# A change to a kernel

A Trainium2 kernel in raw Bass. Each change is traced through the code before it is run; then its result is given, and at the end why.

## The inputs

From the reference program:

~~~python
D_MODEL = 1024
BATCH = 1
SEQ = 512
DEPTH = 1
HEAD_DIM = 64
GRID_W = 64
NA_HEADS = 8
NA_KH = 8
NA_KW = 16
DIL_CONFIGS = ((128, 1), (512, 4), (2048, 16))
DIL_HEADS_PER_GROUP = 4
DIL_HEADS = DIL_HEADS_PER_GROUP * len(DIL_CONFIGS)
DIL_QBLOCK = 64
ROT_DIM = HEAD_DIM // 4
ROPE_THETA = 500000.0
D_FF = -(-8 * D_MODEL // (3 * 256)) * 256
EPS = 1e-6
NEG_INF = -1e30
WA = NA_HEADS * HEAD_DIM
WB = DIL_HEADS * HEAD_DIM
WB_OUT = DIL_HEADS_PER_GROUP * HEAD_DIM
W_IN = 3 * WA + 3 * WB + 2 * D_MODEL
f32 = jnp.float32
DEPTH_2 = 2
CTX_LEN = 256
N_MIXERS = 2
NORM_EPS = 1e-6
ATTN_HEADS = 16
ATTN_KV_HEADS = 4
HEAD_DIM_2 = D_MODEL // ATTN_HEADS
ATTN_GROUP = ATTN_HEADS // ATTN_KV_HEADS
Q_WIDTH = ATTN_HEADS * HEAD_DIM_2
KV_WIDTH = ATTN_KV_HEADS * HEAD_DIM_2
QKV_WIDTH = Q_WIDTH + 2 * KV_WIDTH
AXIS_DIM = HEAD_DIM_2 // 2
ROPE_THETA_2 = 10000.0
Q_BLOCK = 128
HGRN_WIDTH = D_MODEL
HGRN_EXPAND = 128
HGRN_HEADS = HGRN_WIDTH // HGRN_EXPAND
HGRN_DK = HGRN_EXPAND
def setup_inputs(seed=0):
    out = dict(first_inputs(seed))
    for name, value in second_inputs(seed + 1).items():
        if name != "x":
            out[name + "_2"] = value
    return out
def setup_inputs(seed=0):
    import zlib
    import numpy as np
    out = dict(_drawn_inputs(seed))
    spreads = {}
    factors = {'b_ada': 3.108,
     'g_norm1': 8.0,
     'g_norm2': 3.509,
     'b_gate': 8.0,
     'g_qa': 8.0,
     'g_ka': 8.0,
     'g_qb': 8.0,
     'g_kb': 8.0,
     'rpb': 8.0,
     'ctx_2': 4.189,
     'norm_mix_w_2': 3.746,
     'norm_ffn_w_2': 2.685,
     'attn_q_norm_2': 8.0,
     'attn_k_norm_2': 8.0,
     'hgrn_out_norm_2': 24.217}
    for name, (base, spread) in spreads.items():
        noise = np.random.default_rng([zlib.crc32(name.encode()), seed]).standard_normal(out[name].shape)
        drawn = base * np.exp(spread * noise) if base else spread * noise
        out[name] = __import__('jax').numpy.asarray(drawn.astype(out[name].dtype))
    for name, factor in factors.items():
        out[name] = (out[name] * factor).astype(out[name].dtype)
    return out
~~~

## The kernel

This version passes the check below. Parts that the changes do not touch are left out, as marked.

~~~python
from collections import namedtuple
from contextlib import ExitStack
import numpy as np
import concourse.bass as bass
from concourse import mybir
F32 = mybir.dt.float32
F32R = mybir.dt.float32r
BF16 = mybir.dt.bfloat16
U8 = mybir.dt.uint8
ALU = mybir.AluOpType
ACT = mybir.ActivationFunctionType
AX = mybir.AxisListType
NT = 512
NC = 256
TT = NT + NC
# ... lines 16 to 20 left out
USZ = 1024
FT = 22
EPS = 1e-6
def shape_constants():
# ... lines 25 to 75 left out
    reset = np.ones((128, TT), np.float32)
# ... lines 77 to 88 left out
def seg(a, n):
    return ((a, n),)
def ktiles(t0, n):
    return tuple(seg(128 * t, 128) for t in range(t0, t0 + n))
def flat(toks):
    for t in toks:
        if isinstance(t, list):
# ... lines 96 to 98 left out
def frozen(x):
    return type(x)(map(frozen, x)) if type(x) in (list, tuple) else x
class Cell:
    def __init__(self, ap, free=()):
        self.ap, self.rdy, self.free, self.busy = ap, [], list(free), False
class Ring:
    def __init__(self, aps, free=()):
        self.cells = [Cell(a, free) for a in aps]
# ... lines 107 to 115 left out
class Stats:
    def __init__(self, T, W):
        self.T, self.cell, self.f, self.tok, self.late, self.apart = T, W["r"].next(), W["f"], [], [], []
        self.split, self.bank = 6, None
class Part:
    def __init__(self, c0, T, x, x_rdy, h):
        self.c0, self.T, self.x, self.x_rdy, self.h = c0, T, x, [list(t) for t in x_rdy], h
        self.h_rdy = [[] for _ in x]
class Hid:
    def __init__(self, hi, lo, free):
        self.hi, self.lo, self.rdy, self.free = hi, lo, [], list(free)
# ... lines 127 to 132 left out
Square = namedtuple("Square", "x out acc n t_x t_free t_acc first on t_add")
# ... lines 134 to 137 left out
Coef = namedtuple("Coef", "out scale gain t_mod")
# ... lines 139 to 141 left out
HNorm = namedtuple("HNorm", "sq bank n r src dst dview rview gain t_sq t_bank t_mm t_rfree t_ln t_rs t_dfree t_done")
# ... lines 143 to 176 left out
HOutB = namedtuple("HOutB", "o f r sg gain t_in t_nrm t_sg t_mul")
HOutC = namedtuple("HOutC", "f hi lo t_in t_free t_hi t_lo")
Final = namedtuple("Final", "x gain r t_in t_done")
# ... lines 180 to 190 left out
def build_program(nc, t_in, out):
# ... lines 192 to 202 left out
    def dma(queue, dst, src, *waits, name=None):
# ... lines 204 to 207 left out
        put(Dma(queue, dst, src, list(waits), name))
# ... lines 209 to 213 left out
        at = base[0]
        base[0] += (n * size + 31) // 32 * 32
        return place(name, [128, n], dt, at), at
    XL, _ = fixed("XL", 8 * NT)
    XC, XC_at = fixed("XC", 8 * NC)
    HLh, _ = fixed("HLh", 8 * NT, F32R)
    HLl, _ = fixed("HLl", 8 * NT, F32R)
    HCh, HCh_at = fixed("HCh", 8 * NC, F32R)
    HCl, HCl_at = fixed("HCl", 8 * NC, F32R)
# ... lines 223 to 226 left out
    CONST, _ = fixed("CONST", 640)
    COL, _ = fixed("COL", NCOLS)
    MOD1, _ = fixed("MOD1", 48)
    MOD2, _ = fixed("MOD2", 96)
    MOD3, _ = fixed("MOD3", 96)
    COEF, _ = fixed("COEF", 48)
    SMALL, _ = fixed("SMALL", 16)
    ROPE, _ = fixed("ROPE", 1024)
    LBS, _ = fixed("LBS", 40)
    AR = base[0]
# ... lines 237 to 240 left out
    banks = [Cell(PS[:, 512 * i:512 * i + 512]) for i in range(8)]
    scores = Ring([PS[:, 0:768], PS[:, 1024:1792]])
    free_banks = [4, 5, 6, 7]
    def take():
        return banks[free_banks.pop(0)]
    def give(b, *tok):
        b.free = list(flat(tok))
# ... lines 248 to 282 left out
    def getada(src, m, cell):
# ... lines 284 to 287 left out
        u.t_free, u.at = list(cell.free), cell.at
# ... lines 289 to 294 left out
        at, p = [], 0
# ... lines 296 to 307 left out
        at.sort(key=lambda q: q[0])
# ... lines 309 to 323 left out
        at, rings = AR, {}
# ... lines 325 to 335 left out
    def after(key):
        while key not in emitted:
            yield "wait"
# ... lines 339 to 342 left out
    def weave(*pairs):
        left = [[g, w, 0.0, False] for g, w in pairs]
        now = 0.0
        while left:
            known = len(emitted)
            for p in sorted(left, key=lambda q: q[2]):
                before = work[0]
                got = next(p[0], "end")
                if got == "wait":
# ... lines 352 to 355 left out
                now = p[2] = (max(now, p[2]) if p[3] else p[2]) + (work[0] - before + 1) / (p[1][0] if type(p[1]) is list else p[1])
# ... lines 357 to 361 left out
        for _ in gen:
            pass
    def main_with(bg, main, every, first=1, last=None):
        for i, _ in enumerate(main, 1):
            if i % every == 0 and i >= first and (last is None or i < last):
                next(bg, None)
    def bgz(main, every=4):
        i = 0
        for got in main:
            if got == "wait":
# ... lines 372 to 378 left out
        for _ in range(n):
# ... lines 380 to 387 left out
    ada_cells = [Cell(t[:, :]) for t in ADA]
# ... lines 389 to 395 left out
    def ada_load(layer, m, cell=None):
# ... lines 397 to 399 left out
        return getada(f"ada{layer}", m, cell), cell
    def ada_tile(layer, m, u, cell):
        n = 1 if layer == 0 else 2
        cs, t_c = cbc[layer]
        t = tick("v_ada", n)
        put(Ada(u, cs, MODS[layer][:, n * m:n * m + n], col(("b1", "b2", "b3")[layer], m), cdump.ap, t_c, cdump.free))
        if n == 2:
            cdump.free = [(t[0], t[1] - 1)]
        cell.free, cell.at = [t], len(plan)
        mod_tok[(layer, m)] = t
    def ada(layer, tiles):
        for m in tiles:
            ada_tile(layer, m, *ada_load(layer, m))
            yield
    background = []
    def mod(layer, part, k, ctxv=0):
        if layer == 0:
            return MOD1[:, 8 * part + k:8 * part + k + 1]
        j = 2 * (8 * part + k) + ctxv
        return MODS[layer][:, j:j + 1]
    def mtok(layer, m):
        while (layer, m) not in mod_tok:
            next(background[0])
        return mod_tok[(layer, m)]
    coef_n = [0]
    def coef(layer, part, g, ctxv=0):
# ... lines 426 to 428 left out
        s = MOD1[:, 8 * part:8 * part + 8] if layer == 0 else MODS[layer][:, 16 * part + ctxv:16 * part + 16:2]
        t_mod = [mtok(layer, 8 * part + k) for k in range(8)]
# ... lines 431 to 433 left out
    def with_c(main, at, rows, cells, wait, got):
        for i, _ in enumerate(main):
            if i == at:
                got += [dma("act", c, t_in["k_crow"][row, :].partition_broadcast(128), wait) for row, c in zip(rows, cells)]
            yield
    def with_silu(main, at, cells, got):
        for i, _ in enumerate(main):
# ... lines 441 to 446 left out
    def square(sq, k, x, t_x):
# ... lines 448 to 452 left out
        if sq.late and k >= sq.split:
            s, t_sq = sq.late.pop(), tick("a_sq")
# ... lines 455 to 470 left out
        for s, _ in sq.apart:
# ... lines 472 to 501 left out
    def accum(us_of, hid, parts, stats=()):
        m = 0
        while m < 8:
            ua, wide = us_of(128 * m)
            n = sum(u.nk for u in ua)
            for c in range(0, wide, 128):
                t_xs = []
                for c0, T, gate, X, x_rdy in parts:
                    b = take()
                    j = 0
                    for u in ua:
                        terms = [(u.hi[:, k, c:c + 128], u.lo[:, k, c:c + 128], hid[j + k].hi[:, c0:c0 + T],
                                  hid[j + k].lo[:, c0:c0 + T], hid[j + k].rdy) for k in range(u.nk)]
# ... lines 515 to 525 left out
                if c + 128 == wide:
                    for u in ua:
                        release(u, t)
                    if m == 7:
                        for h in hid:
# ... lines 531 to 535 left out
    def pipelined(jobs):
        tail = iter(())
        for job in jobs:
            while True:
# ... lines 540 to 544 left out
                if got == "wait":
                    yield next(tail, "wait")
# ... lines 547 to 557 left out
    def headnorm(sq, bank, src, t_mm, T, gain, W, dst, t_dfree, views=None):
# ... lines 559 to 564 left out
        put(HNorm(s.ap[:, 0:T], b2.ap[:, 0:T], T, r.ap[:, 0:T], src, dst, dview, rview, gain, t1, b2.free, t2,
# ... lines 566 to 571 left out
    def roped(n, t_n, T, perm, W, dst, t_dfree, t_rope, dview=None, xview=None):
# ... lines 573 to 583 left out
    def vproj(src, c0, ntok, lhs, dst, dtok, dfree):
        ua = [getunit(src, ktiles(4 * a, 4), seg(c0, 256)) for a in range(2)]
# ... lines 586 to 609 left out
    def attention(items, W, finish):
# ... lines 611 to 633 left out
        def s2(pair):
            es, t_es = zip(*(st[id(it)] for it in pair))
            nk = pair[0]["n"] // 128
            wide = W["pt"].peek().ap.shape[1] >= 2 * pair[0]["n"]
            cells = [W["pt"].next()] * 2 if wide else [W["pt"].next(), W["pt"].next()]
            at = (0, nk) if wide else (0, 0)
            blocks = [(h, j) for h in range(2) for j in range(nk)]
            step = 4 if wide else 3
# ... lines 642 to 661 left out
        def shares(pair):
            d, toks = W["dg"].next(), []
            for h, it in enumerate(pair):
                m, t_exp = exps.pop(id(it))
# ... lines 666 to 671 left out
        def s3(pair):
            ps, at, toks = zip(*(st.pop(id(it)) for it in pair))
            d = dgs.pop(id(pair[0]))
# ... lines 675 to 679 left out
            put(Pv([p.ap[:, 128 * a:128 * (a + nk)] for p, a in zip(ps, at)], nk, b.ap, [[v for v, _ in vs] for vs in vals], d.ap, list(toks),
# ... lines 681 to 690 left out
        pairs = [items[i:i + 2] for i in range(0, len(items), 2)]
        n = len(pairs)
        for i in range(n + 4):
            turn, read = 0 <= i - 2 < n, 0 <= i - 3 < n
            if turn:
                shares(pairs[i - 2])
            turns = s2(pairs[i - 2]) if turn else iter(())
            for _ in turns:
                yield
                break
            if read:
                done = normed(*s3(pairs[i - 3]))
                yield
            yield from turns
            if read:
                finish(pairs[i - 3][0], *done)
                if "done" in pairs[i - 3][1]:
                    emitted.add(pairs[i - 3][1]["done"])
            if i < n:
                for key in pairs[i][0].get("needs", ()):
                    yield from after(key)
                s1(pairs[i])
                if "scored" in pairs[i][1]:
                    emitted.add(pairs[i][1]["scored"])
                yield
    def out_split(o, t_o, src, hi, lo, t_free):
        t1, t2 = tick("a_ohi"), tick("g_olo")
        put(OutSplit(src, hi, lo, t_o, t_free, t1, t2))
        o.free = [t1, t2]
        return [t1, t2]
    def gates(layer, part, ctxv=0):
        return lambda m: (mod(layer, part, m, ctxv), mtok(layer, 8 * part + m))
    def halves(W):
        out = {}
        for name in "rf":
            cells = [Cell(c.ap[:, a:a + 256], c.free) for c in W[name].cells for a in range(0, c.ap.shape[1] - 255, 256)]
            out[name] = Ring([])
            out[name].cells = cells
        return out
    ready = {}
    def projected(src, cols, srcs):
        if (src, cols) in ready:
            for _ in range(6):
                yield
            return ready.pop((src, cols))
        u = getunit(src, ktiles(0, 8), cols)
        bs = [take() for _ in srcs]
        toks = yield from proj(u, 0, [(b.ap[:, 0:T], hh, rdy, b.free) for b, (c0, T, hh, rdy) in zip(bs, srcs)])
        release(u, toks[-1])
        return bs, toks
    def sums(us, wide, hid, part, gate, st, last):
        for m in range(8):
            u, c = us[128 * m // wide], 128 * m % wide
            b = take()
            terms = [(u.hi[:, k, c:c + 128], u.lo[:, k, c:c + 128], hid[k].hi[:, part.c0:part.c0 + part.T],
                      hid[k].lo[:, part.c0:part.c0 + part.T], hid[k].rdy) for k in range(u.nk)]
            work[0] += 3 * part.T * u.nk
            t = tick("p_mm")
            put(Chunk(b.ap[:, 0:part.T], terms, True, True, [u.tok] + b.free, t))
            gc, t_g = gate(m)
            t2 = tick("v_res")
            put(Resid(part.x[m], b.ap[:, 0:part.T], gc, part.T, t, t_g, part.x_rdy[m], t2))
            part.x_rdy[m] = [t2]
            give(b, t2)
            if last and c + 128 == wide:
                release(u, t)
            square(st, m, part.x[m], [t2])
            yield
        if last:
            for h in hid:
                h.free = [t]
    def normed_part(part, st, cf, t_cf, shift, W, hfree, scaled=None):
        W = {"f": scaled or W["f"]}
        rs = rstd(st)
        yield
        late = None
        for k in range(9):
            if k < 8:
                now = norm_tile(k, part.x, part.x_rdy, part.T, rs, cf[k], t_cf, *shift(k), W, part.h, hfree)
            if late:
# ... lines 771 to 780 stand in the diff
            for _, _, st in accs[max(0, len(accs) - room):]:
                held.append(take())
                st.bank = Cell(held[-1].ap[:, 0:st.T], held[-1].free)
            if room - len(held) > 1:
                spare = [take() for _ in range(room - len(held))]
                scaled = Ring([])
                scaled.cells = [Cell(b.ap[:, 0:256], b.free) for b in spare]
                held += spare
        def beside():
            while side:
                if next(side[0], "end") != "end":
                    return
                side.pop(0)
                starts.pop(0)
        for n, (part, gate, st) in enumerate(accs):
            for _ in sums(us, wide, hid, part, gate, st, n == len(accs) - 1):
                if starts and now >= starts[0]:
# ... lines 798 to 804 stand in the diff
            u = getunit(src, ktiles(0, 8), cols)
            tiles.append((u, take(), take() if ctx else None))
        done = {}
        for part in parts:
            for group in (tiles[0:2], tiles[2:3]):
                for k in range(8):
                    while side and not part.h_rdy[k]:
                        beside()
                    for u, bl, bc in group:
                        b = bl if part.c0 < NT else bc
                        if b is None:
                            continue
                        at = part.c0 % NT
                        t = tick("p_mm") if k == 7 else None
                        put(Chunk(b.ap[:, at:at + part.T], [(u.hi[:, k, 0:128], u.lo[:, k, 0:128], *part.h[k], part.h_rdy[k])],
                                  k == 0, k == 7, [u.tok] + (b.free if k == 0 else []), t))
                        work[0] += 3 * part.T
                        if t:
                            done[(u.k, part.c0 >= NT)] = t
                            if part is parts[-1]:
                                release(u, t)
                    beside()
        while side:
            beside()
        for b in held:
            give(b, all_now())
        for (src, cols, ctx), (u, bl, bc) in zip(keys, tiles):
            ready[(src, cols)] = ([bl, bc], [done[(u.k, False)], done[(u.k, True)]]) if ctx else ([bl], [done[(u.k, False)]])
    def lat_halves():
        cut = lambda ts, a: [t[:, a:a + 256] for t in ts]
        return [Part(a, 256, cut(xl, a), xl_rdy, [(h[:, a:a + 256], l[:, a:a + 256]) for h, l in hl]) for a in (0, 256)]
    def joined(lats, ctx=None):
        for k in range(8):
            xl_rdy[k] = lats[0].x_rdy[k] + lats[1].x_rdy[k]
            hl_rdy[k] = lats[0].h_rdy[k] + lats[1].h_rdy[k]
            if ctx:
                xc_rdy[k], hc_rdy[k] = ctx.x_rdy[k], ctx.h_rdy[k]
    def hids(W):
        return [Hid(a.ap, b.ap, a.free) for a, b in zip(W["hh"].cells, W["hl"].cells)]
    def marked(items, needs, name):
        items[0]["needs"] = needs
        items[-1]["scored"] = name + " scored"
        items[-1]["done"] = name + " done"
        return items
    d_col = dma("sp", COL[:, :], t_in["k_cols"])
    c_at = END - 3 * 4 * USZ
    cb = [place(f"cb{i}", [128, USZ], F32, c_at + 4 * USZ * i)[:, :] for i in range(2)]
    cdump = Cell(place("cdump", [128, USZ], F32, c_at + 8 * USZ)[:, :])
    c1 = place("c1", [128, USZ], F32, XC_at)[:, :]
    d_c1 = dma("act", c1, t_in["k_crow"][0, :].partition_broadcast(128))
    d_const = dma("act", CONST[:, :], t_in["k_const"])
    d_xl = [dma("sp", XL[:, 2 * NT * a:2 * NT * (a + 1)].rearrange("p (k n) -> p k n", k=2),
                t_in["xT"][256 * a:256 * a + 256, :].rearrange("(k p) n -> p k n", p=128)) for a in range(4)]
    cps = PS[:, 0:1024]
    cbc = {0: ([cps], [tick("a_cs")])}
    put(Silu(c1, cps, d_c1, cbc[0][1][0]))
    xl = [XL[:, NT * k:NT * k + NT] for k in range(8)]
    xc = [XC[:, NC * k:NC * k + NC] for k in range(8)]
    xl_rdy, xc_rdy = [[d_xl[k // 2]] for k in range(8)], [[] for _ in range(8)]
    hl = [(HLh[:, NT * k:NT * k + NT], HLl[:, NT * k:NT * k + NT]) for k in range(8)]
    hc = [(HCh[:, NC * k:NC * k + NC], HCl[:, NC * k:NC * k + NC]) for k in range(8)]
    hl_rdy, hc_rdy = [[] for _ in range(8)], [[] for _ in range(8)]
    eps, tiny = SMALL[:, 0:1], SMALL[:, 5:6]
    gq8, gqb8, gaq8 = SMALL[:, 2:3], SMALL[:, 3:4], SMALL[:, 4:5]
    t_eps, t_g8 = tick("v_eps", 2), tick("v_g8", 3)
    put(Setup(d_col))
    LB = LBS[:, :].rearrange("p (a k) -> p a k", a=5)
    l0, l1 = (COL[:, COLS[n][0]:COLS[n][0] + 8] for n in ("lb0", "lb1"))
    W = arena({"va": (1, 4 * 512, F32, 4), "qa": (4, 512, F32, 4), "vb": (1, 3 * 4 * 256, F32, 4),
               "qb": (6, 512, F32, 4), "mk": (1, 1536, F32, 4), "bi": (5, 384, F32, 4), "e": (4, 384, F32, 4),
               "f": (4, 512, F32, 4), "pt": (3, 768, F32, 4), "r": (2, 512, F32, 4), "o": (2, 128, F32, 4), "dg": (2, 128, F32, 4),
               "m": (8, 8, F32, 4)}, [])
    qb2 = [place(f"qb2_{i}", [128, 512], F32, AR + 2048 * i)[:, :] for i in range(6)]
    oah = place("oah", [128, 4 * NT], F32R, HCh_at)
    oal = place("oal", [128, 4 * NT], F32R, HCl_at)
    obs = [[place(f"ob{n}{j}", [128, NT], F32R, XC_at + (4096, 0)[j] + 2048 * i)[:, :] for i, n in enumerate("hl")]
           for j in range(2)]
    oa = [(oah[:, NT * k:NT * k + NT], oal[:, NT * k:NT * k + NT]) for k in range(4)]
    ob = [tuple(o) for o in obs]
    oa_rdy, ob_rdy = [[] for _ in range(4)], [[] for _ in range(2)]
# ... lines 885 to 887 left out
    early = slots([Cell(place(f"early{i}", [128, USZ], F32, AR + 4 * USZ * i)[:, :]) for i in range(12)])
    for i, c in enumerate(ada_cells + early):
        c.at = 6.5 + 0.01 * i
    loads = {m: ada_load(0, m, c) for m, c in zip(first, [None] * 2 + early)}
    st = Stats(NT, W)
    st.bank = Cell(PS[:, 1024:1536])
    st.late, st.split = [*W["pt"].cells, *W["f"].cells], 1
# ... lines 895 to 903 left out
    def v_tiles(k):
        if k % 2 == 0:
            v_tiles.unit = getunit("w_in", ktiles(k, 2), seg(1024, 512))
# ... lines 907 to 916 left out
    def started():
        o = COEF[:, 0:8]
        late = None
# ... lines 920 to 945 left out
    scores.cells[1].free = st.bank.free
# ... lines 947 to 959 left out
    scores.cells[0].free = [t_first, t_c1]
# ... lines 961 to 983 left out
    def na_qk(j, which):
        u = getunit("w_in", ktiles(0, 8), seg(128 * j + (0 if which == "q" else 512), 128))
# ... lines 986 to 1003 left out
    def bias_load(n, t_free):
        if n < 24:
            c = W["bi"].next()
            k, h, wide = n % 6 // 2, 2 * (n // 6) + n % 2, windows[n % 6 // 2]
            biases[n] = (c.ap[:, 0:wide[1]], dma("sp", c.ap[:, 0:wide[1]],
                                                 t_in["k_bias"][h, :, wide[2]:wide[2] + wide[1]], t_free,
# ... lines 1010 to 1056 left out
    def dl_qk(j, g, which):
        u = getunit("w_in", ktiles(0, 8), seg((1536 if which == "q" else 1536 + 768) + 256 * g + 128 * j, 128))
# ... lines 1059 to 1116 left out
    def gate_proj(m, off, W):
        u = getunit("w_in", ktiles(0, 8), seg(3840 + 128 * (off + m), 128))
# ... lines 1119 to 1129 left out
    def qb2_cells():
        na_done = all_now()
        for i, (g, w_) in enumerate([(g, w_) for g in range(3) for w_ in ("q", "k")]):
            qb_cells[(w_, g, 1)] = Cell(qb2[i], na_done)
# ... lines 1134 to 1159 left out
    def ctx_part(gate):
        return (NT, NC, gate, xc, xc_rdy)
    def merge(W, hid):
        for p in range(4):
            hs = [hid[(2 * p + q) % len(hid)] for q in range(2)]
# ... lines 1165 to 1181 left out
            for off, src, nk, o, ord_ in ((0, "w_proj_a", 4, oa, oa_rdy), (8, "w_proj_b", 2, ob, ob_rdy)):
                u = getunit(src, ktiles(0, nk), seg(256 * p, 256))
# ... lines 1184 to 1203 left out
            if p:
                yield from accum(lambda c0, p=p: ([getunit("w_o", ktiles(2 * (p - 1), 2), seg(c0, 512))], 512),
                                 prev, [lat_part(gates(0, 2))])
            prev = hs
    def ffn(W, hid, li, srcs, accs):
        done = 0
        groups = [list(range(4 * g, min(4 * g + 4, FT))) for g in range(6)]
        pend = []
        def out_of(g):
            tiles = groups[g]
            def us(c0):
                wide = USZ // len(tiles)
                return [getunit(f"ffo{li}", ktiles(tiles[0], len(tiles)), seg(c0, wide))], wide
            return accum(us, [hid[i % len(hid)] for i in tiles], accs)
        for i in range(FT):
            h = hid[i % len(hid)]
            bs, ts_ = yield from projected(f"ffi{li}", seg(128 * i, 128), srcs)
# ... lines 1221 to 1228 left out
            bs, ts_ = yield from projected(f"ffi{li}", seg(2816 + 128 * i, 128), srcs)
# ... lines 1230 to 1239 left out
            if pend and i != FT - 2:
                yield from out_of(pend.pop())
# ... lines 1242 to 1244 left out
    def ffn_end(hid, li):
        return ([getunit(f"ffo{li}", ktiles(FT - 2, 2), seg(c0, 512)) for c0 in (0, 512)], 512,
                [hid[i % len(hid)] for i in (FT - 2, FT - 1)])
    def ffn_first(li, ctx):
        return [(f"ffi{li}", seg(c, 128), ctx) for c in (0, 2816, 128)]
    blk = all_now()
    W = arena({"hh": (6, 512, F32R, 4), "hl": (6, 512, F32R, 4), "f": (4, 512, F32, 4), "r": (2, 512, F32, 4)}, blk, c_at)
    hid = hids(W)
# ... lines 1253 to 1256 left out
    run(with_c(merge(W, hid), 40, [1, 2], cb, blk, d_cb))
# ... lines 1258 to 1263 left out
    H2, lats = halves(W), lat_halves()
    turnover([getunit("w_o", ktiles(6, 2), seg(c0, 512)) for c0 in (0, 512)], 512, hid[0:2],
             [(p, gates(0, 2), Stats(256, H2)) for p in lats], [],
             lambda p, st, f: normed_part(p, st, cf, t_cf, lambda k: (mod(0, 3, k), mtok(0, 24 + k)), H2, obu, f),
             ffn_first(0, False), 5)
# ... lines 1269 to 1271 left out
    ctx = Part(NT, NC, xc, xc_rdy, hc)
    def ctx_norm(free):
        one, two = (c.ap for c in W["r"].cells)
        own = {"r": Ring([one[:, 0:256]], free), "f": Ring([two[:, 0:256], two[:, 256:512]], free)}
        st = Stats(NC, own)
# ... lines 1277 to 1280 left out
        yield from normed_part(ctx, st, cf, t_cf, lambda k: (mod(1, 0, k, 1), mtok(1, k)), own, free)
    def with_ctx_norm(main):
        side = ctx_norm(all_now())
        for i, _ in enumerate(main):
# ... lines 1285 to 1288 left out
    main_with(bg, with_ctx_norm(with_silu(ffn(W, hid, 0, [(0, NT, hl, hl_rdy)], [lat_part(gates(0, 5))]), 9, cb, d_cb)), 5, 15, 216)
# ... lines 1290 to 1292 left out
    kcols = (seg(1024, 128), seg(1152, 128))
    qcols = lambda i: tuple((64 * (8 * (i // 4) + i % 4 + d), 64) for d in (0, 4))
    hfree = all_now()
    H2, lats = halves(W), lat_halves()
    cf, t_cf = coef(1, 1, "nm0", 0)
    turnover(*ffn_end(hid, 0), [(p, gates(0, 5), Stats(256, H2)) for p in lats], [ctx],
             lambda p, st, f: normed_part(p, st, cf, t_cf, lambda k: (mod(1, 0, k, 0), mtok(1, k)), H2, hfree, f),
             [("qkv", c, True) for c in (*kcols, qcols(0))], 5)
    joined(lats, ctx)
    blk = all_now()
    W = arena({"f": (4, 512, F32, 4), "r": (2, 512, F32, 4), "hh": (2, TT, F32R, 4), "hl": (2, TT, F32R, 4),
               "q": (2, TT, F32, 4), "k": (2, TT, F32, 4), "v": (1, 6 * 256, F32, 4), "e": (4, TT, F32, 4),
               "pt": (2, 2 * TT, F32, 4), "o": (2, 128, F32, 4), "dg": (2, 128, F32, 4), "m": (8, 8, F32, 4)}, blk, c_at)
    hid = hids(W)
    cat = [(0, NT, hl, hl_rdy), (NT, NC, hc, hc_rdy)]
    def qk2(cell, cols, g, name):
        if ("qkv", cols) in ready:
            (b1, b2), (t1, t2) = ready.pop(("qkv", cols))
            yield
            s1 = squared(b1.ap, t1, NT, W)
        else:
# ... lines 1314 to 1319 left out
            t2, = yield from proj(u, 0, [(b2.ap[:, 0:NC], hc, hc_rdy, b2.free)])
            release(u, t2)
        s2 = squared(b2.ap[:, 0:NC], t2, NC, W)
        emitted.add(name + " projected")
        def tail():
            yield
            n = W["f"].next()
            t5 = headnorm(s1, b1, b1.ap, t1, NT, g, W, n.ap, n.free)
            yield
            r2 = headnorm(s2, b2, b2.ap[:, 0:NC], t2, NC, g, W, cell.ap[:, NT:TT], cell.free)
            yield
            yield
            cell.rdy = [roped(n, t5, NT, perm2, W, cell.ap[:, 0:NT], cell.free, d_rope2), r2]
            for _ in range(4):
                yield
            emitted.add(name)
        yield
        return tail()
    def lhs_cat(i, k):
        if i < 4:
            return lhs_nat(i, k)
        j = i - 4
        return hc[k][0][:, 128 * j:128 * j + 128], hc[k][1][:, 128 * j:128 * j + 128], hc_rdy[k]
    v2 = W["v"].cells[0].ap.rearrange("p (t n) -> p t n", t=6)
    v2_tok = []
    kcells = W["k"].cells
    qcell = {}
    def qtile(i):
        qcell[i] = W["q"].next()
        return (yield from qk2(qcell[i], qcols(i), gaq8, f"q2 {i}"))
    def att_items(i, hslot):
        res = []
        todo = [(*tile, h) for tile in (("l", 0), ("c", 0), ("l", 1), ("l", 2), ("c", 1), ("l", 3)) for h in range(2)]
        for kind, t, h in todo:
            c0 = 128 * t + (0 if kind == "l" else NT)
            k0, n = (0, TT) if kind == "l" else (NT, NC)
            it = {"n": n, "c0": c0, "h": h, "hs": hslot}
            def scores(c0=c0, k0=k0, n=n, h=h):
                q, k = qcell[i], kcells[i // 4]
                p0 = 64 * h
                mms = [(slice(a, min(a + 512, n)), q.ap[p0:p0 + 64, c0:c0 + 128],
                        k.ap[p0:p0 + 64, k0 + a:k0 + min(a + 512, n)]) for a in range(0, n, 512)]
                return mms, [q.rdy, k.rdy]
            def scored_by(tok, last=(kind == "l" and t == 3 and h == 1)):
                if last:
                    qcell[i].free = [tok]
            kv = 2 * (i // 4) + h
            it["scores"], it["scored_by"], it["e"] = scores, scored_by, W["e"].next
            it["values"] = lambda jj, kv=kv, t0=(0 if kind == "l" else 4): (v2[:, t0 + jj, 64 * kv:64 * kv + 64], v2_tok)
            res.append(it)
        return res
    def make2(it, o, t_o):
        h, c0 = it["hs"], it["c0"]
        if c0 == 0:
            h.rdy = []
        h.rdy += out_split(o, t_o, o.ap, h.hi[:, c0:c0 + 128], h.lo[:, c0:c0 + 128], h.free)
    def out2(i, hs):
        return accum(lambda c0: ([getunit("awo", (qcols(i),), seg(c0, 512))], 512),
                     [hs], [lat_part(gates(1, 2, 0)), ctx_part(gates(1, 2, 1))])
    vals = vproj("qkv", 1280, 6, lhs_cat, lambda i: v2[:, i, :], v2_tok, blk)
    def some_of(gen, n):
        for _ in range(n):
            if next(gen, "end") == "end":
                return
            yield
    run(pipelined([qk2(kcells[0], kcols[0], col("ak"), "k2 0"), some_of(vals, 4),
                   qk2(kcells[1], kcols[1], col("ak"), "k2 1"), some_of(vals, 4), qtile(0), some_of(vals, 5)]))
    claim(False)
    heads, dense = [], []
    for i in range(8):
        heads += marked(att_items(i, hid[i % 2]), [f"q2 {i}"] + ["q2 1 projected"] * (i == 0) + [f"out2 {i - 2}"] * (i > 1), f"att {i}")
    for i in range(8):
        if i < 7:
            dense += [after(f"att {i - 1} scored")] if i > 0 else []
            dense += [qtile(i + 1)]
        if 0 < i < 7:
            dense += [after(f"att {i - 1} done"), out2(i - 1, hid[(i - 1) % 2]), note(f"out2 {i - 1}")]
    weave((attention(heads, W, make2), 1.25), (pipelined(dense), 1.0))
    claim(True)
    RS = ROPE[:, 0:TT]
    hfree = all_now()
    d_rs = dma("act", RS, t_in["k_reset"], hfree)
# ... lines 1402 to 1418 stand in the diff
        for i, _ in enumerate(main):
            if i == 20:
                t_hm.append(tick("v_hmask"))
                put(HMask(HMASK, mstage, d_hm, t_hm[0]))
            yield
    main_with(bg, with_mask(ffn(W, hid, 1, cat, [lat_part(gates(1, 5, 0)), ctx_part(gates(1, 5, 1))])), 6)
# ... lines 1425 to 1431 stand in the diff
               "R": (1, 2 * NT, F32, 4), "A": (1, NT, F32, 4), "kt": (1, TT + 1, F32, 4), "S": (4, 128, F32, 4),
               "f": (1, NT, F32, 4), "r": (1, NT, F32, 4), "hh": (2, NT, F32R, 4), "hl": (2, NT, F32R, 4),
               "pe": (4, 8, F32, 4), "de": (4, 8, F32, 4)}, blk)
    hid = hids(W)
    vx = Cell(place("vx", [128, 6 * 256], F32, XC_at)[:, :], blk)
    vcell = [W["v"].cells[0], vx]
    W["R"] = Ring([W["R"].cells[0].ap, *(t[:, :] for t in ADA)], blk)
    HM = HMASK.rearrange("p (l n) -> p l n", l=7)
    t_zero = tick("v_zero")
    put(Zero(W["kt"].cells[0].ap[:, 0:1], blk, t_zero))
    H = {}
    def parts_of(c):
        return c.ap[:, TT:2 * TT], c.ap[:, 0:TT]
    def hgate(h, d):
        if h > 1:
            yield from after(f"levels {h - 2}")
        bs, toks = yield from projected("hin", seg(2048 + 1024 * d + 128 * h, 128), cat)
        if h > 0:
            yield from after(f"diag {h - 1}")
        a, g = (W["ek"].cells[0], W["kt"].cells[0]) if (h, d) == (0, 1) else (W["t"].next(), W["t"].next())
        lnf = g.ap[:, d:TT + d]
        t_z = []
        for b, t, (c0, T, _, _) in zip(bs, toks, cat):
            t1 = tick("v_zmax")
            put(ZMax(a.ap[:, c0:c0 + T], b.ap[:, 0:T], t, a.free, t1))
            give(b, t1)
            t_z.append(t1)
        t_s = tick("a_sigm", 3)
        put(Sigm(a.ap[:, 0:TT], t_z, t_s[1] - 3))
        def tail():
            kc, xc_ = W["kk"].next(), W["xy"].next()
            t_f, t_kk, t_g, t_k = tick("v_f"), tick("v_kk"), tick("a_lng"), tick("a_lnk")
            put(GateF(a.ap[:, 0:TT], kc.ap, lnf, LB[:, 4, h:h + 1], LB[:, 0, h:h + 1], [t_s, t_lb], t_f, kc.free, t_kk,
                      g.free + [t_zero], t_g, t_k))
            yield
            yield
            pend, dec = W["pe"].next(), W["de"].next()
            t_p, t_end, t_dec, t_y = tick("v_scan"), tick("v_pend"), tick("a_dec"), tick("g_y")
            x, y = parts_of(xc_)
            put(GateX(d, x, y, g.ap, a.ap[:, 0:TT], pend.ap, dec.ap, [t_g, d_rs], xc_.free, t_p, pend.free, dec.free,
                      t_end, t_dec, [t_p, t_k, t_y]))
            g.free = [t_end]
            a.free = [t_y]
            kc.rdy, xc_.rdy = [t_kk], [t_p, t_y]
            H[(h, d)] = (xc_, kc, pend, dec, [t_end, t_dec])
            emitted.add(f"gate {h} {d}")
            yield
        yield
        return tail()
    def hq(h):
        if h > 1:
            yield from after(f"levels {h - 2}")
        bs, toks = yield from projected("hin", seg(128 * h, 128), cat[:1])
        q = W["q"].next()
        t = tick("a_qcopy")
        put(QCopy(q.ap, bs[0].ap, toks[0], q.free, t))
        give(bs[0], t)
        q.rdy = [t]
        H[("q", h)] = q
        emitted.add(f"q {h} of the mixer")
        yield
    def hg(h):
        if h > 1:
            yield from after(f"head {h - 2}")
        bs, toks = yield from projected("hin", seg(1024 + 128 * h, 128), cat[:1])
        s = W["sg"].next()
        t = tick("v_zmax")
        put(ZMax(s.ap, bs[0].ap, toks[0], s.free, t))
        give(bs[0], t)
        t_s = tick("a_sigm", 3)
        put(Sigm(s.ap, [t], t_s[1] - 3))
        s.rdy = [t_s]
        H[("g", h)] = s
        emitted.add(f"g {h} of the mixer")
        yield
    def hscan(h, O):
        q = H[("q", h)]
        vc = vcell[(h // 2) % 2]
        vv = vc.ap.rearrange("p (t n) -> p t n", t=6)[:, :, 128 * (h % 2):128 * (h % 2) + 128]
        order = ([4, 5, 0, 1, 2], [5, 4, 3, 2, 1])
        lats = ([0, 1, 2, 3], [3, 2, 1, 0])
        t_eke, t_eqe = {}, {}
        def keys(d):
# ... lines 1515 to 1544 left out
        ek = keys(0)
# ... lines 1546 to 1549 left out
        ek = keys(1)
# ... lines 1551 to 1581 left out
    def hlevels(h, At, a_tok):
        q = H[("q", h)]
        cells = [H[(h, d)][0] for d in range(2)]
        done = {}
        def left(lv):
            b = 1 << lv
            n = NT // (2 * b)
            R = W["R"].next()
# ... lines 1590 to 1593 left out
            for d, c in enumerate(cells):
                at, step = (0, b) if d == 0 else (b, -b)
                D.append(bass.AP(tensor=c.ap.tensor, offset=c.ap.offset + at,
                                 ap=[[2 * TT, 128], [2 * b, n], [TT + step, 2], [1, b]]))
# ... lines 1598 to 1628 left out
    def hhead(h):
# ... lines 1630 to 1638 left out
        R = W["R"].next()
# ... lines 1640 to 1672 left out
        now = all_now()
        for c in (H[(h, 0)][0], H[(h, 1)][0], q):
            c.free = now
# ... lines 1676 to 1715 left out
    def hwo(h0, stats=()):
        yield from after(f"head {h0 + 1}")
        yield from accum(lambda c0: ([getunit("hwo", ktiles(h0, 2), seg(c0, 512))], 512),
                         heads_out[h0:h0 + 2], [lat_part(gates(2, 2, 0))], stats)
        emitted.add(f"out of heads {h0}")
    def hwo6():
        yield from after("head 6")
        yield from accum(lambda c0: ([getunit("hwo", ktiles(6, 1), seg(0, 1024))], 1024), heads_out[6:7],
                         [lat_part(gates(2, 2, 0))])
    def hv(p):
# ... lines 1726 to 1729 left out
        yield from vproj("hin", 4096 + 256 * p, 6, lhs_cat,
                         lambda i: c.ap.rearrange("p (t n) -> p t n", t=6)[:, i, :], c.rdy, c.free)
        emitted.add(f"v {p} of the mixer")
    spare = [place(f"late{i}", [128, NT], F32R, AR + at)[:, :] for i, at in enumerate((45056, 48160, 30720, 33792))]
    heads_out = [hid[h % 2] for h in range(6)] + [Hid(spare[0], spare[1], []), Hid(spare[2], spare[3], [])]
# ... lines 1735 to 1744 left out
    hfree = all_now()
    H2, lats = halves({"f": W["R"], "r": W["r"]}), lat_halves()
    cf, t_cf = coef(2, 4, "nf1", 0)
    turnover([getunit("hwo", ktiles(7, 1), seg(0, 1024))], 1024, heads_out[7:8],
             [(p, gates(2, 2, 0), Stats(256, H2)) for p in lats], [],
             lambda p, st, f: normed_part(p, st, cf, t_cf, lambda k: (mod(2, 3, k, 0), mtok(2, 24 + k)), H2, hfree, f),
             ffn_first(2, False), 5)
    joined(lats)
    W = arena({"hh": (6, NT, F32R, 4), "hl": (6, NT, F32R, 4), "f": (4, NT, F32, 4), "r": (2, 512, F32, 4)}, all_now())
    hid = hids(W)
    run(ffn(W, hid, 2, cat[:1], [lat_part(gates(2, 5, 0))]))
    put(Table("natural_log_exp_and_others"))
    H2, lats = halves(W), lat_halves()
# ... lines 1758 to 1766 left out
    turnover(*ffn_end(hid, 2), [(p, gates(2, 5, 0), Stats(256, H2)) for p in lats], [], final_part, [], 5)
    steps = with_splits(plan)
    with ExitStack() as ctx:
        S = {}
        for n in [*count, "a_hi", "g_lo", "v_lo", *(f"d_raw{i}" for i in range(NRAW))]:
            S[n] = ctx.enter_context(nc.semaphore("s_" + n))
        block = ctx.enter_context(nc.Block())
# ... lines 1774 to 1788 left out
        def _(eng):
# ... lines 1790 to 1799 left out
            def split(st):
# ... lines 1801 to 1881 left out
            def scan_k(st):
# ... lines 1883 to 1888 left out
                else:
                    eng.activation(st.ek[:, 128:TT], st.y[:, 128:TT], ACT.Exp).then_inc(S["a_eke"], 1)
# ... lines 1891 to 1921 left out
            own = {Dma: dma_, Table: table, Silu: silu_c, Split: split, Square: square_, Rstd: rstd_, NormA: norm_a,
# ... lines 1923 to 1930 left out
        def _(eng):
# ... lines 1932 to 1936 left out
            def split(st):
# ... lines 1938 to 1972 left out
            own = {Dma: dma_, Split: split, Square: square_, HRope: hrope, OutSplit: osplit, GateX: gate_x, DiagK: diag_k,
# ... lines 1974 to 1978 left out
        def _(eng):
# ... lines 1980 to 2007 left out
            def coef_(st):
                v.wait_ge(st.t_mod)
                eng.scalar_tensor_tensor(out=st.out, in0=st.scale, scalar=1.0, in1=st.gain, op0=ALU.add,
# ... lines 2011 to 2015 left out
            def hnorm(st):
# ... lines 2017 to 2021 left out
                eng.scalar_tensor_tensor(out=d, in0=s, scalar=st.gain, in1=r, op0=ALU.mult,
# ... lines 2023 to 2096 left out
            def gate_x(st):
                v.wait_ge(st.t_in, st.t_free)
                first = st.g[:, 0:TT]
                if st.back:
                    eng.tensor_tensor_scan(st.x, first, RS, 0.0, ALU.add, ALU.mult).then_inc(S["v_scan"], 1)
                    v.wait_ge(st.t_scan, st.t_pfree, st.t_dfree)
                    eng.tensor_tensor(st.pend[:, 0:6], st.x[:, 127:TT:128], st.g[:, 128:TT + 1:128],
                                      ALU.add).then_inc(S["v_pend"], 1)
                else:
                    eng.tensor_tensor_scan(st.x, RS, first, 0.0, ALU.mult, ALU.add).then_inc(S["v_scan"], 1)
                    v.wait_ge(st.t_scan, st.t_pfree, st.t_dfree)
                    eng.tensor_copy(st.pend[:, 0:6], st.x[:, 127:TT:128]).then_inc(S["v_pend"], 1)
# ... lines 2109 to 2126 left out
            def hout_b(st):
                v.wait_ge(st.t_in)
                eng.scalar_tensor_tensor(out=st.f, in0=st.o, scalar=st.gain, in1=st.r, op0=ALU.mult,
# ... lines 2130 to 2135 left out
            def final(st):
                v.wait_ge(st.t_in)
                eng.scalar_tensor_tensor(out=st.x, in0=st.x, scalar=st.gain, in1=st.r, op0=ALU.mult,
# ... lines 2139 to 2261 left out
SOURCES = {
# ... lines 2263 to 2265 left out
    "ffo1": ("ffn_w_out_2", 0), "hin": ("hgrn_w_in_2", 0), "hwo": ("hgrn_w_o_2", 0), "ffi2": ("ffn_w_in_2", 1),
    "ffo2": ("ffn_w_out_2", 1),
}
def pack_weights(x, units):
    w = np.empty(sum(128 * u.sz for u in units), np.float32)
    for u in units:
        name, layer = SOURCES[u.key[0]]
        m = x[name][layer]
# ... lines 2274 to 2276 left out
        _, rows, cols = u.key
# ... lines 2278 to 2284 left out
def build(nc):
    shapes = {"k_crow": [3, 1024], "xT": [1024, 512], "ctxT": [1024, 256], "k_cols": [128, NCOLS], "k_bias": [8, 128, 896],
              "k_const": [128, 640], "k_rope": [2, 128, 1024], "k_reset": [128, TT],
# ... lines 2288 to 2312 left out
~~~

## The check

Each version is built for the chip and then run in the instruction-level simulator with its race detector on. The run must end, and the outputs must be finite and agree with the reference within bounds. A version can fail by a data race, a semaphore race, a deadlock, NaN or inf, wrong values, a read of memory that it has not written, or a refusal by the build. The simulator fills memory that was never written with NaN and refuses most reads of bytes that still belong to an earlier tile.

## Change 1, to the kernel above

~~~diff
--- before.py
+++ after.py
@@ -771,10 +771,12 @@
                 norm_low(*late, W, part.h, part.h_rdy, hfree)
             late = now
             yield
-    def turnover(us, wide, hid, accs, others, norm_of, keys, wait):
+    def turnover(us, wide, hid, accs, others, norm_of, keys, wait, early=()):
         side, starts, now = [], [], 0
         st = accs[-1][2]
         st.late, st.split = [st.f.cells.pop() for _ in range(3)], 5
+        if len(accs) > 2:
+            accs[0][2].late, accs[0][2].split = list(early), 5
         held, scaled = [], None
         if keys:
             room = 8 - sum(1 + ctx for _, _, ctx in keys)
@@ -798,7 +800,7 @@
                     beside()
                 now += 1
             side.append(norm_of(part, st, scaled))
-            starts.append(now + wait)
+            starts.append(now + (2 if early and n == 0 else wait))
         parts = others + [p for p, _, _ in accs]
         tiles = []
         for src, cols, ctx in keys:
@@ -1402,17 +1404,17 @@
     HMASK = ROPE[:, TT:TT + 224].bitcast(U8)
     mstage = place("hmstage", [128, 896], F32, AR + 60000)[:, :]
     d_hm, t_hm = dma("act", mstage, t_in["k_hmask"], hfree), []
-    def with_ctx(us, layer, part, norm_part, gain, at, keys, wait):
+    def with_ctx(us, layer, part, norm_part, gain, at, keys, wait, early):
         H2, lats = halves(W), lat_halves()
         ctx = Part(NT, NC, xc, xc_rdy, hc)
         cfl, cfc = (coef(at, norm_part + 1, gain, v) for v in (0, 1))
         turnover(*us, [(p, gates(layer, part, int(p is ctx)), Stats(256, H2)) for p in (ctx, *lats)], [],
                  lambda p, st, f: normed_part(p, st, *(cfc if p is ctx else cfl),
                                               lambda k: (mod(at, norm_part, k, int(p is ctx)), mtok(at, 8 * norm_part + k)),
-                                              H2, hfree, f), keys, wait)
+                                              H2, hfree, f), keys, wait, early)
         joined(lats, ctx)
     with_ctx(([getunit("awo", (qcols(6), qcols(7)), seg(c0, 512)) for c0 in (0, 512)], 512, hid[0:2]), 1, 2, 3, "nf0", 1,
-             ffn_first(1, True), 5)
+             ffn_first(1, True), 5, [Cell(c.ap[:, 0:NC], hfree) for c in W["e"].cells[0:3]])
     W = arena({"hh": (6, TT, F32R, 4), "hl": (6, TT, F32R, 4), "f": (4, TT, F32, 4), "r": (2, 512, F32, 4)}, all_now(), c_at)
     hid = hids(W)
     def with_mask(main):
@@ -1425,7 +1427,8 @@
     put(Table("natural_log_exp_and_others"))
     hfree = all_now()
     with_ctx(ffn_end(hid, 1), 1, 5, 0, "nm1", 2,
-             [("hin", seg(c, 128), ctx) for c, ctx in ((2048, True), (3072, True), (0, False))], 5)
+             [("hin", seg(c, 128), ctx) for c, ctx in ((2048, True), (3072, True), (0, False))], 5,
+             [Cell(W["f"].cells[i].ap[:, 512:TT], hfree) for i in range(3)])
     blk = all_now()
     W = arena({"v": (1, 6 * 256, F32, 4), "xy": (4, 2 * TT, F32, 4), "kk": (2, TT, F32, 4), "q": (2, NT, F32, 4),
                "sg": (2, NT, F32, 4), "t": (2, TT + 1, F32, 4), "ek": (1, TT + 1, F32, 4), "eq": (1, NT, F32, 4),
~~~

### Trace

1. The diff, hunk by hunk.
- Hunk 1: `turnover` gains `early=()`. With more than two entries in `accs`, the first part's `Stats` gets `late = list(early)` and `split = 5`.
- Hunk 2: the entry in `starts` for `n == 0` becomes `now + 2` instead of `now + wait` when `early` is not empty. This alters the order of `put` calls and the use of ring `H2["f"]`.
- Hunk 3: `with_ctx` passes `early` on. The first call gives three cells `c.ap[:, 0:NC]` of `W["e"].cells[0:3]`, freed by `hfree`.
- Hunk 4: the second call gives three cells `W["f"].cells[i].ap[:, 512:TT]`, `i` in 0..2, freed by a new `hfree`.

2. Which calls change? The three direct `turnover` calls with `lats` alone, and the last one with `final_part`, have two entries in `accs` and empty `early`, so both new conditions are false. Only the two `with_ctx` calls change, with `accs` ordered `(ctx, *lats)`. `accs[0][2]` is the context's `Stats`, T = 256.

3. Does `late` hold enough cells? `square` reads `if sq.late and k >= sq.split: s, t_sq = sq.late.pop(), tick("a_sq")`. `sums` calls `square(st, m, ...)` for m = 0..7. With split 5, m = 0..4 take the ordinary path and m = 5, 6, 7 each pop one cell: three pops for three cells. `list(early)` is a copy, so `early` stays non-empty for the test in hunk 2. Each cell is [128, 256] fp32 in SBUF, the same shape as the half cells popped for `accs[-1]`. The count matches.

4. Is PSUM accounting altered? First call: `ffn_first(1, True)` gives `room = 8 - (2 + 2 + 2) = 2`, so `accs[1:]` get a bank, the context gets none, and `room - len(held) = 0` leaves `scaled = None`. Second call: `room = 8 - (2 + 2 + 1) = 3`, so all three get a bank and `scaled` is again `None`. The diff changes none of these numbers. It does give the context in the first call `late` cells with `bank = None`. How `square` and `rstd` treat that pair lies in lines 448 to 501, which are left out. The fields `apart` and `bank` have defaults in `Stats.__init__`, and no printed line ties `late` to a bank.

5. First call: are the `e` cells free? `"e": (4, TT, F32, 4)` is the attention's exp buffer. `weave(...)` has finished, and `hfree = all_now()` is taken after `claim(True)`. Every earlier reader and writer of `e` is therefore covered by the cells' `free`, and `Square` carries a `t_free` field. `halves(W)` cuts only rings `r` and `f`, so `e` is not otherwise used in this turnover. The ScalarE square writes each cell before any read.

6. Does `mstage` overlap those cells? `mstage` sits at `AR + 60000` for 896 × 4 = 3584 bytes, so [60000, 63584). Its DMA waits only on the same `hfree`, so an overlap with a new ScalarE write would be unordered. The body of `arena` is left out apart from `at, rings = AR, {}`; the sum takes the dictionary's order.
- `f` 4 × 2048 = 8192, ending at 8192.
- `r` 4096, ending at 12288.
- `hh`, `hl`, `q`, `k` 6144 each, ending at 36864.
- `v` 6144, ending at 43008.
- `e` 4 × 3072, ending at 55296.
- `pt` 2 × 6144, covering [55296, 67584).

The new cells are [43008, 44032), [46080, 47104) and [49152, 50176). `mstage` lies inside `pt`, more than 9 KiB above the last of them. The offsets 45056, 48160, 30720 and 33792 of `spare` can test this packing against the later arena: `v` 6144, `xy` 24576 ends at 30720, which is the third offset, and `kk`'s second cell starts at 33792, the fourth. Sequential packing holds, and there is no overlap.

7. Second call: does `halves` also hand out columns 512:768? Here `"f": (4, TT, F32, 4)`. The cut is `range(0, c.ap.shape[1] - 255, 256)`, and with `shape[1] = 768` this is `range(0, 513, 256)` = 0, 256, 512. Each `f` cell yields three pieces, 0:256, 256:512 and 512:768, twelve in all, with index 3i + j for cell i and piece j. The early cells `W["f"].cells[i].ap[:, 512:TT]` for i = 0, 1, 2 are the same bytes as `H2["f"].cells[2]`, `[5]` and `[8]`.

8. Are those pieces taken out of the ring? `[st.f.cells.pop() for _ in range(3)]` removes indices 11, 10, 9, which is all of cell 3. Indices 0..8 stay, including 2, 5 and 8. Two `Cell` objects now cover each of three byte ranges, each with its own `free` list. A token stored on one is not seen through the other.

9. Who uses the ring meanwhile? `Stats.f` is `W["f"]` of `H2`, and `normed_part` sets `W = {"f": scaled or W["f"]}`, which is `H2["f"]` since `scaled` is `None`. The steps run as follows.
- `now` 0..7: context sums. The late squares at m = 5, 6, 7 write the bytes of pieces 8, 5 and 2 (`pop` takes from the end), their cells' `free` holding `hfree` alone.
- `starts[0] = 8 + 2 = 10`. At `now` = 10 `beside()` runs `rstd(st)` for the context, which consumes `sq.apart`.
- `now` 11..18: `norm_tile` for k = 0..7 and `norm_low`, passed the ring.
- `now` 8..15: first latent half, whose ordinary squares have access to the same ring through `st.f`.

The context norm has eight tiles against nine ring cells, so it too can draw one of indices 2, 5, 8 if each tile draws one cell. Those draws follow `rstd` through `rs`, so they may be ordered after the late reads by data flow.

10. The unprotected draws are those of the squares. If an ordinary square after the first draws a ring cell, four draws fall in m = 1..4 of the context and two at `now` 9, 10 before `rstd`. Four consecutive indices of nine always include one of 2, 5, 8, since these recur every third index. The late square then overwrites bytes that an earlier square wrote and an accumulating add on another engine read (`Square` has `on` and `t_add`, and GpSimd lists `Square: square_`). Its cell's `free` holds only `hfree`, which predates that read. In the other direction, a latent square can overwrite a late cell before `rstd` reads it, as the ring cell's `free` holds no such token. The Trainium skill, "Trainium Architecture — The Big Picture", states that engines synchronise only through semaphores. The draw itself is in lines 448 to 470, left out. The printed `st.f.cells.pop()` shows that late cells are meant to be exclusive of the ring, and hunk 4 breaks this.

11. The earlier start. `starts[0] = 10` moves the context norm three steps forward. `normed_part` passes `part.x_rdy` and `hfree`, both set before `now` = 8. `hfree` covers the previous readers of `hc`, and `while side and not part.h_rdy[k]: beside()` still gates the matmuls. `Stats` takes its `r` cell at construction: three of four halves, unchanged. This hunk adds no missing wait.

12. Weighing. The first call's cells are disjoint from `mstage` and covered by `hfree`. The second call's cells alias three live ring cells with separate token lists. No printed line closes this. Possible outcomes are an unordered access flagged by the race detector, a wrong sum of squares for the context if a cell is overwritten before `rstd`, or a pass if data flow happens to order every reuse. The detector would meet the unordered write before outputs are compared, so the forecast is a data race in the second `with_ctx` turnover.

Verdict before the run: it fails with a data race (chance of passing: 33 in 100).

### Result

The version failed with a data race.

~~~text
RaceCondition: Single-core race (core 0)
WRITE(f_120_215) without proper synchronization with prior op READ(f_120_215) which is Pool instruction #399, but this WRITE is only synchronized with Pool instructions through #395.
Prior Instruction I-6938 :  PL TensorTensor wait:S[s_g_sqadd]>=46 out=[dt.float32@r_124_219_set:[[512, 128], [1, 256]]] in=[dt.float32@r_124_219_set:[[512, 128], [1, 256]], dt.float32@f_120_215_set+512:[[768, 128], [1, 256]]] op=AluOpType.add  update:S[s_g_sqadd]++1
Current Instruction I-4257 : ACT Activation wait:S[s_v_res]>=304 out=[dt.float32@f_120_215_set+512:[[768, 128], [1, 256]]] in=[dt.float32@XC_50_set+1792:[[2048, 128], [1, 256]], 0, 1, 0] func=ActivationFunctionType.Square  update:S[s_a_sq]++1
~~~

## Trying a fix

Steps 7 to 10 found it. The ACT Square of `XC` at 1792, tile k=7, writes `f` at +512, piece 2 of `H2["f"]`, while GpSimd's add I-6938 (Pool #399) may still read it. The early cells must leave the ring, so `with_ctx` pops them from `H2["f"]`.

~~~diff
--- before.py
+++ after.py
@@ -1407,4 +1407,5 @@
     def with_ctx(us, layer, part, norm_part, gain, at, keys, wait, early):
         H2, lats = halves(W), lat_halves()
+        early = early or [H2["f"].cells.pop() for _ in range(3)]
         ctx = Part(NT, NC, xc, xc_rdy, hc)
         cfl, cfc = (coef(at, norm_part + 1, gain, v) for v in (0, 1))
@@ -1429,5 +1430,5 @@
     with_ctx(ffn_end(hid, 1), 1, 5, 0, "nm1", 2,
              [("hin", seg(c, 128), ctx) for c, ctx in ((2048, True), (3072, True), (0, False))], 5,
-             [Cell(W["f"].cells[i].ap[:, 512:TT], hfree) for i in range(3)])
+             [])
     blk = all_now()
     W = arena({"v": (1, 6 * 256, F32, 4), "xy": (4, 2 * TT, F32, 4), "kk": (2, TT, F32, 4), "q": (2, NT, F32, 4),
~~~

In the second call pieces 11, 10 and 9 become the early cells, `turnover` pops 8, 7 and 6, and six pieces remain in the ring. No byte range has two owners, and each piece keeps the `free` tokens that `halves` copied. The first call keeps its `e` cells and five ring pieces. The smaller ring alters reuse order, but six exceeds the first call's five. A second fault from the earlier context norm could still show. Chance of passing: 88 in 100.

The patched version passed the check.

The run confirms that with one `Cell` per range the second turnover passes, with both earlier starts kept; neither start was tested alone, and the patched version was not run on a chip. The patch cures the fault. It gives up three ring pieces, nine down to six. "must leave the ring" is too strong: cells on bytes outside `H2["f"]` would also do. The first call's `e` cells need no mending.

## Why change 1 failed

Rule, from the code: reuse waits on the tokens of the `Cell` held, so two cells over one range give no order between a use through one and a use through the other, unless some other wait gives it. Before the change, `st.f.cells.pop()` took the last part's late cells out of the ring. The Trainium skill, "Trainium Architecture — The Big Picture", says engines are ordered only by semaphores, so on a chip the square can overwrite data the add has not yet read (not run).

The trace in hindsight. Steps 7, 8 and 10 decided it and hold. Step 10 rested on left-out lines for the ring draw; the message shows Pool reading that piece. Its "one of 2, 5, 8" is piece 2 in the reported pair. Its reverse hazard rests on the same alias, absent from the patched version; that order was not reported by any run. Step 4's doubt (`late` with `bank = None`), step 6's inferred packing and step 11's earlier start rested on left-out lines; the patched version keeps all three and passes in the simulator.

To carry over. When a change hands out scratch as a new `Cell` over a slice of an arena buffer, check whether another cell still in use covers those bytes with its own `free` list, and if so whether some other wait orders the two uses. Here that meant recomputing how `halves` cuts the buffer at its current width and which pieces stay in the ring.
